# A change to a kernel

A Trainium2 kernel in Tile. Each change is traced through the code before it is run; then its result is given, and at the end why.

## The inputs

From the reference program:

~~~python
D_MODEL = 1024
BATCH = 1
SEQ = 512
DEPTH = 2
A_PATTERNS = ((128, 1), (512, 4), (2048, 16))
A_GROUPS = 3
A_HEADS = 8
A_HEAD_DIM = 64
A_WIDTH = A_HEADS * A_HEAD_DIM
A_BLOCK = 128
M_HEADS = 16
M_Q_LORA = 256
M_KV_LORA = 128
M_NOPE = 64
M_ROPE = 32
M_V = 64
M_WIDTH = M_HEADS * M_V
ROPE_THETA = 10000.0
Q_BLOCK = 128
REL_BUCKETS = 32
REL_MAX_DIST = 2048
N_BIAS_HEADS = A_GROUPS * A_HEADS
EPS = 1e-6
NEG_INF = -1e30
SPLIT_SIZES = (3 * A_GROUPS * A_WIDTH, A_WIDTH, M_Q_LORA, M_KV_LORA, M_ROPE, M_WIDTH, 2 * D_MODEL)
D_IN = sum(SPLIT_SIZES)
SPLIT_IDX = tuple(sum(SPLIT_SIZES[:i + 1]) for i in range(len(SPLIT_SIZES) - 1))
CONV_WIDTH = D_MODEL
CONV_K = 3
POOL_WIDTH = D_MODEL
POOL_GROUPS = 4
POOL_WINDOWS = (2, 4, 8, 16)
N_HEADS = 16
N_KV_HEADS = 4
HEAD_DIM = D_MODEL // N_HEADS
WINDOW = 128
BLOCK = 128
N_BUCKETS = 32
MAX_DISTANCE = 128
N_BRANCHES = 3
D_FF = -(-8 * D_MODEL // (3 * 256)) * 256
NEG_INF_2 = -1e30
Q_WIDTH = N_HEADS * HEAD_DIM
def setup_inputs(seed=0):
    out = dict(first_inputs(seed))
    for name, value in second_inputs(seed + 1).items():
        if name != "x":
            out[name + "_2"] = value
    return out
def setup_inputs(seed=0):
    import zlib
    import numpy as np
    out = dict(_drawn_inputs(seed))
    spreads = {}
    factors = {'b_ada': 8.0,
     'norm_g': 8.0,
     'q_norm_g': 8.0,
     'kv_norm_g': 8.0,
     'final_norm_g': 12.909,
     'pool_scale_2': 15.353,
     'attn_sink_2': 64.0,
     'g_ffn_2': 3.027,
     'g_final_2': 8.057,
     'g_mix_2': 2.85,
     'rel_bias_2': 6.016}
    for name, (base, spread) in spreads.items():
        noise = np.random.default_rng([zlib.crc32(name.encode()), seed]).standard_normal(out[name].shape)
        drawn = base * np.exp(spread * noise) if base else spread * noise
        out[name] = __import__('jax').numpy.asarray(drawn.astype(out[name].dtype))
    for name, factor in factors.items():
        out[name] = (out[name] * factor).astype(out[name].dtype)
    return out
~~~

## The kernel

This version passes the check below. Parts that the changes do not touch are left out, as marked.

~~~python
import numpy as np
import concourse.bacc as bacc
import concourse.bass as bass
import concourse.tile as tile
from concourse import mybir
from concourse.bass_utils import run_bass_kernel_spmd
from concourse.masks import make_identity
F32 = mybir.dt.float32
F32R = mybir.dt.float32r
BF16 = mybir.dt.bfloat16
I32 = mybir.dt.int32
AF = mybir.ActivationFunctionType
ALU = mybir.AluOpType
AX = mybir.AxisListType
P = 128
S = 512
D = 1024
KD = D // P
DEPTH = 2
# ... lines 20 to 29 left out
MM = 3500
MS = 300
BF = 5000
BT = 7000
BM = 7000
# ... lines 35 to 41 stand in the diff
DG = 2000
MG = 2000
FIRST = 24
EPS = 1e-6
AG, AH, AD = 3, 8, 64
AW = AH * AD
MH = 16
MLA_SCALE = 96 ** -0.5
O_Z = 3 * AG * AW
O_CQ = O_Z + AW
# ... lines 52 to 56 left out
B_K, B_V, B_GA, B_GP, B_GT = 5120, 5376, 5632, 6656, 7680
# ... lines 58 to 65 left out
def shape_constants():
    hot1 = np.zeros((33, NT1), np.float32)
# ... lines 68 to 75 left out
    hot2 = np.zeros((33, NT2), np.float32)
# ... lines 77 to 80 left out
    mask = np.zeros((P, 4 * P), np.float32)
    mask[:, 3 * P:] = np.where(np.arange(P)[None, :] <= np.arange(P)[:, None], 0.0, NEG)
    edge = np.ones((4, 16), np.float32)
    for g, w in enumerate(POOL_W):
        for t in range(w // 2):
            edge[g, t] = w / (t + w // 2)
        for t in range(S - w // 2 + 1, S):
            edge[g, 16 - (S - t)] = w / (S - t + w // 2)
    edge = np.broadcast_to(edge.reshape(1, 64), (P, 64))
    inv = (1.0 / np.power(np.float32(10000.0), np.arange(0, 32, 2, dtype=np.float32) / np.float32(32))).astype(np.float32)
    row = np.arange(P)
    freq = np.tile(inv, 8).reshape(P, 1)
    sign = np.where(row % 64 < 32, 1.0, -1.0).reshape(P, 1)
    parity = np.stack([row % 32 < 16, row % 32 >= 16], axis=1)
    small = np.ascontiguousarray(np.concatenate([mask, edge, freq, sign, parity], axis=1), np.float32)
# ... lines 96 to 102 stand in the diff
        self.end = None
def lay_out(get, cols, k0, k1):
    def lay(inputs):
        w = get(inputs)
        w = w[k0 * P:k1 * P][:, cols]
        return w.reshape(k1 - k0, P, -1).transpose(1, 0, 2).reshape(P, -1)
    return lay
class Order:
    def __init__(self):
        self.items, self.now = [], 0.0
    def put(self, it):
        for dep, lag in it.after:
            assert dep.end is not None
            self.now = max(self.now, dep.end + lag)
        self.now += it.cost
        it.end = self.now
        self.items.append(it)
    def add(self, items):
        for it in items:
            self.put(it)
    def weave(self, *streams, hold=0):
        total = [sum(i.cost for i in x) or 1 for x in streams]
        at, done = [0] * len(streams), [0.0] * (len(streams) - 1) + [float(hold)]
        while True:
            best = None
            for k, x in enumerate(streams):
                if at[k] == len(x):
                    continue
                it = x[at[k]]
                if any(dep.end is None for dep, _ in it.after):
                    continue
                wait = max([0.0] + [dep.end + lag - self.now for dep, lag in it.after])
                key = (wait, (done[k] + it.cost / 2) / total[k])
                if best is None or key < best[0]:
                    best = (key, k)
            if best is None:
                assert all(at[k] == len(x) for k, x in enumerate(streams))
                return
            k = best[1]
            it = streams[k][at[k]]
# ... lines 143 to 149 left out
class Kernel:
    RAW, HL, AHEAD = 4, 4, 3
# ... lines 152 to 158 left out
        self.hp = pool("hilo", self.HL)
# ... lines 160 to 168 left out
    def t(self, dt=F32, shape=(P, S)):
        return self.tp.tile(list(shape), dt, tag="t", name=self.name("t"))
    def ps(self):
        return self.psp.tile([P, S], F32, tag="ps", name=self.name("ps"))
    def small(self, n):
        return self.sp.tile([P, n], F32, tag=f"s{n}", name=self.name("sm"))
    def held(self, n, dt=F32, tag=None):
        return self.cp.tile([P, n], dt, tag=tag or f"held{n}", name=self.name("held"))
# ... lines 177 to 179 left out
    def split(self, y, shift=None, factor=None):
        nc = self.nc
        hi, lo = self.t(F32R), self.t(F32R)
        if factor is not None:
            nc.scalar.activation(hi, y, AF.Copy, scale=factor)
            nc.vector.scalar_tensor_tensor(lo, y, factor, hi.bitcast(F32), ALU.mult, ALU.subtract)
        elif shift is None:
            nc.scalar.copy(hi, y)
            nc.vector.tensor_tensor(lo, y, hi.bitcast(F32), ALU.subtract)
        else:
            nc.scalar.activation(hi, y, AF.Identity, bias=shift)
            nc.vector.scalar_tensor_tensor(lo, y, shift, hi.bitcast(F32), ALU.add, ALU.subtract)
        return hi, lo
    def splits(self, ys):
# ... lines 194 to 196 left out
        for hi, y in zip(his, ys):
            nc.scalar.copy(hi, y)
        for hi, lo, y in zip(his, los, ys):
            nc.vector.tensor_tensor(lo, y, hi.bitcast(F32), ALU.subtract)
# ... lines 201 to 206 left out
    def proj(self, get, cols, K, x, evac, m=P, step=8, grain=2, part=slice(0, S)):
        kt, out, box = K // P, [], {}
        for a in range(0, kt, step):
            b = min(kt, a + step)
            for c in range(a, b, grain):
                def fn(tiles, a=a, c=c, d=min(b, c + grain)):
                    if c == 0:
                        box["ps"] = self.ps()
                    if c == a:
                        box["w"], = tiles
                    ps, xs = box["ps"], x()
                    hi, lo = box["w"]
                    for k in range(c, d):
                        s = slice((k - a) * m, (k - a + 1) * m)
                        self.mm3(ps[:m, part], (hi[:, s], lo[:, s]), [v[:, part] for v in xs[k]], k == 0, k == kt - 1)
                    if d == kt:
                        evac(ps)
# ... lines 224 to 241 stand in the diff
                        mm(ps, lhsT=xh, rhs=hi[:, s], start=k == 0, stop=False)
                        mm(ps, lhsT=xl, rhs=hi[:, s], start=False, stop=False)
# ... lines 244 to 268 stand in the diff
        if acc is None:
            acc = self.t()
            nc.scalar.activation(acc, y, AF.Square)
            return acc
        sq = self.t()
        nc.scalar.activation(sq, y, AF.Square)
        (adder or nc.vector).tensor_tensor(acc, acc, sq, ALU.add)
        return acc
    def row_sums(self, acc, m=4):
        ps = self.ps()
        for j in range(m):
            self.nc.tensor.matmul(ps[:, j:j + 1], lhsT=acc[:, j * P:(j + 1) * P], rhs=self.ones[:, 0:1], start=True, stop=True)
        return ps
    def root(self, ps, n, by=None, m=4):
        nc = self.nc
        v, rc, e = (self.small(4)[:, 0:m] for _ in range(3))
        nc.vector.tensor_scalar(v, ps[:, 0:m], 1.0 / n, 0.0 if by is not None else EPS, ALU.mult, ALU.add)
        if by is not None:
            nc.vector.tensor_tensor(v, v, by, ALU.mult)
            nc.vector.tensor_tensor(v, v, by, ALU.mult)
            nc.vector.tensor_scalar(v, v, EPS, None, ALU.add)
        nc.scalar.activation(rc, v, AF.Sqrt)
        nc.vector.reciprocal(rc, rc)
        nc.vector.tensor_tensor(e, rc, rc, ALU.mult)
        nc.vector.tensor_tensor(e, e, v, ALU.mult)
        nc.vector.tensor_scalar(e, e, -0.5, 1.5, ALU.mult, ALU.add)
        nc.vector.tensor_tensor(rc, rc, e, ALU.mult)
        return rc
    def diagonal(self, rc, m=4):
        dg = self.t()[:, 0:m * P]
        self.nc.vector.tensor_tensor(
            dg.rearrange("p (j q) -> p j q", j=m), self.ident.unsqueeze(1).to_broadcast([P, m, P]),
            rc.unsqueeze(2).to_broadcast([P, m, P]), ALU.mult)
        return dg
    def spread(self, dg, out=None):
        if out is None:
            out = self.t()
        n = out.shape[-1]
        ps = self.ps()
        self.nc.tensor.matmul(ps[:, 0:n], lhsT=self.ones, rhs=dg, start=True, stop=True)
        self.nc.scalar.copy(out, ps[:, 0:n])
        return out
    def half_norm_items(self, l, half):
        st, nc = self.st, self.nc
# ... lines 313 to 315 left out
        def root(_):
            st["sums"] = self.diagonal(self.root(st["sums"], D, m=2), 2)
        def spread(_):
            if half == 0:
                st["r"] = self.t()
            self.spread(st.pop("sums"), st["r"][:, hs])
        def tiles(ks):
            def fn(_):
# ... lines 324 to 331 left out
                for k in ks:
                    nc.scalar.activation(st["h"][k][0][:, hs], ys[k], AF.Identity, bias=self.mod[l][:, k:k + 1])
                for k in ks:
                    hi, lo = st["h"][k]
                    nc.vector.scalar_tensor_tensor(lo[:, hs], ys[k], self.mod[l][:, k:k + 1], hi[:, hs].bitcast(F32), ALU.add, ALU.subtract)
                if half and ks[-1] == KD - 1:
                    st.pop("x"), st.pop("r"), st.pop("acc")
            return Item(0, fn)
        return [Item(60, stats), Item(0, root), Item(430, spread)] + [tiles((2 * i, 2 * i + 1)) for i in range(4)]
    def norm_items(self, acc, n, key):
        st = self.st
        def stats(_):
            st[key] = self.row_sums(st.pop(acc))
        def root(_):
            rc = st[key, "column"] = self.root(st[key], n)
            st[key] = self.diagonal(rc)
        def spread(_):
            st[key] = self.spread(st[key])
        a = Item(150, stats)
        b = Item(0, root, after=[(a, 500)])
        return [a, b, Item(860, spread, after=[(b, 3500)])]
    def two_norms_items(self):
        st = self.st
        def stats(_):
            st["r1"], st["r"] = self.row_sums(st.pop("acc")), self.row_sums(st.pop("acc2"))
        def root(_):
            r1 = self.root(st["r1"], D)
            r = self.root(st["r"], D, r1)
            self.nc.vector.tensor_tensor(r, r, r1, ALU.mult)
            st["r", "column"] = r
            st["r"], st["r1"] = self.diagonal(r), self.diagonal(r1)
        def spread(_):
            st["r"], st["r1"] = self.spread(st["r"]), self.spread(st["r1"])
        return [Item(300, stats), Item(0, root), Item(1720, spread)]
    def warm_sqrt(self, _):
        self.nc.scalar.activation(self.small(4), self.ones[:, 0:4], AF.Sqrt)
    def normed(self, y, g, r):
        out = self.t()
        self.nc.vector.scalar_tensor_tensor(out, y, g, r, ALU.mult, ALU.mult)
        return out
# ... lines 372 to 389 stand in the diff
        rows = [rows[:, 528 * i:528 * i + 528] for i in range(4)]
        self.kh = [x[:, 0:S] for x in rows]
# ... lines 392 to 402 stand in the diff
        return s
    def gated(self, out, s, y):
        self.nc.vector.scalar_tensor_tensor(out, s, 1.0, y, ALU.add, ALU.mult)
    def warm(self, n):
        ps = self.ps()
        for _ in range(n):
            self.nc.tensor.matmul(ps, lhsT=self.zeros[:, 0:P], rhs=self.zeros, start=True, stop=True)
    def setup_rest(self, _):
        nc, ap = self.nc, self.ap
        self.sm = self.const(list(ap["small"].shape))
        nc.gpsimd.dma_start(self.sm, ap["small"])
# ... lines 414 to 416 left out
        nc.gpsimd.dma_start(self.sink, ap["sink"].to_broadcast([P, DEPTH * 16]))
        self.pos = self.t(I32)
        nc.gpsimd.dma_start(self.pos, ap["positions"].to_broadcast([P, S]))
    def clear_pads(self, _):
        wide = self.held(D, F32R)
        self.st["nbias"] = self.load_bias2(0)
        self.spare = [wide[:, 0:S], wide[:, S:D], self.held(S, F32R)]
# ... lines 424 to 463 left out
    def bias_load(self, _):
# ... lines 465 to 477 left out
    def bias_tables(self, _):
# ... lines 479 to 485 left out
        self.rows1 = [self.dp.tile([8, P, w], F32, name=f"rows1{g}") for g, w in enumerate((N0, N1, N1))]
        for dst, r0, a, w in zip(self.rows1, (0, 8, 16), (0, N0, N0 + N1), (N0, N1, N1)):
            nc.gpsimd.dma_start(dst, self.dt1[r0:r0 + 8, a:a + w].unsqueeze(1).to_broadcast([8, P, w]))
    def bias_rows2(self, _):
        self.rows2 = self.dp.tile([16, P, NT2], F32, name="rows2")
        self.nc.gpsimd.dma_start(self.rows2, self.dt2.unsqueeze(1).to_broadcast([16, P, NT2]))
    def view(self, ap, offset, dims):
        return bass.AP(ap.tensor, ap.offset + offset, [list(d) for d in dims])
    def load_bias1(self, hp):
        nc = self.nc
        bt = self.bp.tile([P, 1024], F32, tag="bias", name=self.name("bias"))
        for h2 in range(2):
            h = 2 * hp + h2
            o = h2 * 512
            for p in range(4):
                nc.gpsimd.dma_start(bt[32 * p:32 * p + 32, o:o + 256], self.view(self.rows1[0], h * P * N0 + 127 + p * (N0 - 1), [[4 * (N0 - 1), 32], [1, 256]]))
            for g in (1, 2):
                nc.gpsimd.dma_start(bt[:, o + 128 + 128 * g:o + 256 + 128 * g], self.view(self.rows1[g], h * P * N1 + 127, [[N1 - 1, P], [1, P]]))
        return bt
    def load_bias2(self, j):
        nc = self.nc
        bt = self.bp.tile([P, 1024], F32, tag="bias", name=self.name("bias"))
        for h2 in range(2):
            nc.gpsimd.dma_start(bt[:, 384 * h2:384 * h2 + 384], self.view(self.rows2, (2 * j + h2) * P * NT2 + 127, [[NT2 - 1, P], [1, 384]]))
        return bt
    def ada_weights(self, l):
        mod = self.const([P, 24])
# ... lines 513 to 522 stand in the diff
        def lay(j):
            return lambda inputs: inputs["w_ada"][l][:, j * P:(j + 1) * P].T
        order = [j for k in range(8) for j in (8 + k, k)] + list(range(16, 24))
# ... lines 526 to 537 stand in the diff
        if l is not None:
            n //= DEPTH
            a += l * n
        return self.cols[:, a:a + n]
    def first_layer(self, l):
        nc = self.nc
        st = self.st
        get = lambda name: (lambda inputs: inputs[name][l])
        w_in = get("w_in")
        H = lambda: st["h"]
        rng = lambda a, n: slice(a, a + n)
        pv = lambda x: x.rearrange("f (i p) -> f p i", p=4)
        def norm_tile(k):
            def fn(_):
                if k == 0:
                    st["h"] = []
                self.ada_finish(l, slice(k, k + 1))
                y = self.normed(st["x"][k], self.gs[l][:, k:k + 1], st["r"])
# ... lines 556 to 563 stand in the diff
            st[f"cq{i}"] = y
            st["cqa"] = self.square_into(st.get("cqa"), y)
        def ckv_evac(ps):
            y = self.t()
            nc.scalar.copy(y, ps)
            st["ckv"] = y
            st["cka"] = self.square_into(None, y)
        def kr_evac(ps):
# ... lines 572 to 578 left out
        def latent_norm(_):
            r, g = st.pop("rq"), self.col("q_norm_g", l)
            st["cq"] = [self.split(self.normed(st.pop(f"cq{i}"), g[:, i:i + 1], r)) for i in range(2)]
            r = st.pop("rkv")
            st["ckvn"] = [self.split(self.normed(st.pop("ckv"), self.col("kv_norm_g", l), r))]
        kr = np.arange(32) + O_KR
        kr = np.tile(np.concatenate([kr[:16], kr[:16], kr[16:], kr[16:]]), 2)
# ... lines 586 to 592 stand in the diff
            (nc.scalar.copy if i % 2 else nc.vector.tensor_copy)(y, ps)
            st["v"][g, i] = y
        vals = []
        for g in range(AG):
            def x(g=g):
# ... lines 598 to 604 stand in the diff
                o = y.rearrange("f (b p i) -> f b p i", b=4, p=4)
                i = ps.rearrange("f (b i p) -> f b p i", b=4, p=4)
            elif g == 0:
                o, i = y, ps
            else:
                o, i = y.rearrange("f (p i) -> f p i", p=4), pv(ps)
            nc.scalar.activation(o, i, AF.Copy, scale=0.125 if what == 0 else 1.0)
            st["qk", hp, what, g] = y
        def qk(hp):
            out = []
            for g in range(AG):
                for what in range(2):
                    out += self.proj(w_in, rng((what * 3 + g) * AW + hp * P, P), D, H,
# ... lines 618 to 620 left out
            y = self.t()
            self.gated(y, self.sigmoid2(ps), ps)
            st[key] = y
        SEG = ((0, 256), (256, 384), (384, 512))
# ... lines 625 to 631 stand in the diff
                if b == 3:
                    last = l == DEPTH - 1 and hp == 3
                    if not last:
                        st["nbias"] = self.load_bias1((hp + 1) % 4)
                ml = st["ml", hp].rearrange("p (v g h b) -> p v g h b", v=2, g=3, h=2)
                nm = st["nm", hp].rearrange("p (g h b) -> p g h b", g=3, h=2)
                lo = 128 if b == 0 else 0
                seg = lambda g: slice(lo if g == 0 else SEG[g][0], SEG[g][1])
                pss = [self.ps(), self.ps()]
                for g in range(3):
                    q, k = st["qk", hp, 0, g], st["qk", hp, 1, g]
                    ks = slice(max(b - 1, 0) * P if g == 0 else b * P, (b + 1) * P)
                    for h2 in range(2):
                        rows = slice(64 * h2, 64 * h2 + 64)
                        nc.tensor.matmul(pss[h2][:, seg(g)], lhsT=q[rows, b * P:(b + 1) * P], rhs=k[rows, ks], start=True, stop=True)
                pr2 = self.pp.tile([P, 1280], F32, tag="p", name=self.name("p"))
                for h2 in range(2):
                    pr = st["pr", hp][h2, b] = pr2[:, 512 * h2:512 * h2 + 512]
                    for g in range(3):
                        s = seg(g)
                        nc.vector.tensor_tensor_reduce(
                            out=pr[:, s], in0=pss[h2][:, s], in1=st["bias"][:, 512 * h2 + s.start:512 * h2 + s.stop], scale=1.0, scalar=NEG,
                            op0=ALU.add, op1=ALU.max, accum_out=ml[:, 0, g, h2, b:b + 1])
                    nc.vector.tensor_scalar(nm[:, :, h2, b], ml[:, 0, :, h2, b], -1.0, None, ALU.mult)
                    for g in range(3):
                        s = seg(g)
                        nc.scalar.activation(pr[:, s], pr[:, s], AF.Exp, bias=nm[:, g, h2, b:b + 1], accum_out=ml[:, 1, g, h2, b:b + 1])
            return Item(1300, fn)
        def combine(hp):
            v5 = lambda x: x.rearrange("p (v g h b) -> p v g h b", v=2, g=3, h=2)
            v4 = lambda x: x.rearrange("p (g h b) -> p g h b", g=3, h=2)
            def gather(_):
                u = st["u", hp] = self.small(48)
# ... lines 665 to 697 left out
        def scale(hp, b):
            def fn(_):
                cv = st["cf", hp].rearrange("p (g h b) -> p g h b", g=3, h=2)
                lo = 128 if b == 0 else 0
                for h2 in range(2):
                    pr = st["pr", hp][h2, b]
                    for g in range(3):
                        s = slice(lo if g == 0 else SEG[g][0], SEG[g][1])
                        nc.vector.tensor_scalar(pr[:, s], pr[:, s], cv[:, g, h2, b:b + 1], None, ALU.mult)
            return Item(0, fn)
        def turn(hp, h2, b):
            def fn(_):
                pr = st["pr", hp].pop((h2, b))
                lo = 128 if b == 0 else 0
                ps = self.ps()
                for c in range(lo, 512, P):
                    nc.tensor.transpose(ps[:, c:c + P], pr[:, c:c + P], self.ident)
                pt = self.t()
                (nc.scalar.copy if h2 else nc.vector.tensor_copy)(pt[:, lo:], ps[:, lo:])
                st["pt", h2, b] = pt
            return Item(436, fn)
        def mix(hp, b):
            def fn(_):
                if b == 0:
                    st["po"] = self.ps()
                    nc.tensor.matmul(st["po"], lhsT=self.zeros[:, 0:P], rhs=self.zeros, start=True, stop=False)
# ... lines 724 to 727 left out
                for n, (g, blk, c, nat) in enumerate(todo):
                    for h2 in range(2):
                        rows = slice(64 * h2, 64 * h2 + 64)
# ... lines 731 to 736 left out
                    nc.vector.scalar_tensor_tensor(pv(y), po.rearrange("f (p i) -> f p i", p=4), 0.5, pv(st.pop(("z", hp))), ALU.mult, ALU.mult)
                    st["ya", hp] = self.split(y)
                    if hp == 3:
                        st["v"] = {}
# ... lines 741 to 750 stand in the diff
            head = vals[0:3] + nm[0:2] + [vals[3], first[0], nm[2], first[1], nm[3], first[2], nm[4], first[3], nm[5], vals[4], nm[6]]
            head += vals[5:8] + lat[1]
            vals = vals[8:]
        nq, nk = self.norm_items("cqa", 256, "rq"), self.norm_items("cka", 128, "rkv")
# ... lines 755 to 767 stand in the diff
        for hp in range(4):
            gate = self.proj(w_in, rng(O_Z + hp * P, P), D, H, lambda ps, hp=hp: z_evac(ps, ("z", hp)))
            fill += gate
            if hp < 3:
# ... lines 772 to 791 left out
            tm += f[:2] + [t[0, 0], t[1, 0]]
            for b in range(4):
                tm += f[b + 2:b + 3] + ([t[0, b + 1], t[1, b + 1]] if b < 3 else []) + [m[b]]
        self.first_rest(l, sc, tm, fill)
    def mla_values(self, l, half):
        st, nc = self.st, self.nc
        def x():
            hi, lo = st["ckvn"][0]
            return [[(hi[:, i * P:(i + 1) * P], lo[:, i * P:(i + 1) * P])] for i in range(4)]
        def evac(i, ps):
# ... lines 802 to 804 left out
        cols = np.concatenate([np.arange(64) + h * P + 64 for h in range(8 * half, 8 * half + 8)])
        return self.proj_rows(lambda inputs: inputs["w_ukv"][l], cols, 512, 128, x, evac, 1)
    def first_rest(self, l, sc, tm, fill):
        nc, st = self.nc, self.st
        add, weave = self.order.add, self.order.weave
        get = lambda name: (lambda inputs: inputs[name][l])
        w_in = get("w_in")
        H = lambda: st["h"]
        rng = lambda a, n: slice(a, a + n)
# ... lines 814 to 837 left out
        def heads(j):
            out = []
            if j % 2 == 0:
                cols = np.concatenate([np.arange(16) + h * 96 + o for p in (2 * j, 2 * j + 2) for o in (64, 80) for h in (p, p + 1)])
                out += self.proj(get("w_uq"), cols, 256, lambda: st["cq"], lambda ps: rope_evac(ps, j))
            cols = np.concatenate([np.arange(64) + h * 96 for h in (2 * j, 2 * j + 1)])
            out += self.proj(get("w_uq"), cols, 256, lambda: st["cq"], lambda ps: uq_evac(ps, j))
            cols = np.concatenate([np.arange(64) + h * P for h in (2 * j, 2 * j + 1)])
# ... lines 846 to 871 left out
            def fn(_):
                pr, sm = st["p", h], st["st", h]
                nc.vector.reciprocal(sm[:, 12:16], sm[:, 8:12])
                for b in range(4):
                    seg = pr[:, SEG[b]:SEG[b + 1]]
                    nc.vector.tensor_scalar(seg, seg, sm[:, 12 + b:13 + b], None, ALU.mult)
            return Item(0, fn)
        def turn(h, k):
            def fn(_):
                pr = st["p", h]
                ps = self.ps()
                for b in range(k, 4):
                    nc.tensor.transpose(ps[:, b * P:(b + 1) * P], pr[:, SEG[b] + k * P:SEG[b] + (k + 1) * P], self.ident)
                pt = self.t()
                (nc.scalar.copy if (h + k) % 2 else nc.vector.tensor_copy)(pt[:, k * P:], ps[:, k * P:])
                st["pt", h % 2, k] = pt
            return Item(109 * (4 - k), fn)
        def mix(j, k):
            def fn(_):
                if k == 0:
                    st["po"] = self.ps()
                po = st["po"]
                for h2 in range(2):
                    h = 2 * j + h2
                    nc.tensor.matmul(po[64 * h2:64 * h2 + 64, k * P:], lhsT=st["mv", h // 8, k][:, (h % 8) * 64:(h % 8) * 64 + 64],
                                     rhs=st["pt", h2, k][:, k * P:], start=k == 0, stop=k == 3)
                if k == 3:
                    y = self.t()
                    nc.vector.scalar_tensor_tensor(y, po, 0.5, st.pop(("mz", j)), ALU.mult, ALU.mult)
                    st["ym", j] = y
                    st.pop(("p", 2 * j)), st.pop(("p", 2 * j + 1))
# ... lines 903 to 914 left out
        fill, sc, tm = list(mv), [], []
        per = -(-len(out_a) // 6)
        for j in range(8):
# ... lines 918 to 923 left out
            if j == 1:
                vals = self.mla_values(l, 1)
# ... lines 926 to 950 left out
        weave(sc, tm, fill, hold=HOLDM)
# ... lines 952 to 988 left out
        def wo_half(ps, f, half):
# ... lines 990 to 995 left out
            for k in range(max(f - 1, 0), f if f < 7 else 8):
                sq = st["acc"][:, hs] if k == 0 else self.t()[:, hs]
                nc.scalar.activation(sq, st["xr"][k][:, hs], AF.Square)
                if k:
                    (nc.vector if k > 5 else nc.gpsimd).tensor_tensor(st["acc"][:, hs], st["acc"][:, hs], sq, ALU.add)
# ... lines 1001 to 1022 left out
    def ahead(self, x, gname, l, f):
# ... lines 1024 to 1026 left out
    def second_layer(self, l):
        nc, st = self.nc, self.st
        get = lambda name: (lambda inputs: inputs[name][l])
        w_in = get("w_in_2")
        H = lambda: st["h"]
        rng = lambda a, n: slice(a, a + n)
        HN = lambda: st["hn"]
        def norm(gname, wide, more):
            def tiles(ks):
                def fn(_):
                    if ks[0] == 0:
                        st["h"] = []
                    g = self.col(gname, l)
                    ys = [self.normed(st["x"][k], g[:, k:k + 1], st["r"]) for k in ks]
                    st["h"] += self.splits(ys)
                    if ks[-1] == KD - 1 and gname == "g_mix_2":
                        st["xd"] = self.dp.tile([P, KD * S], F32, name=self.name("xd"))
                        for i, x in enumerate(st.pop("x")):
                            nc.sync.dma_start(st["xd"][:, i * S:(i + 1) * S], x)
# ... lines 1046 to 1048 left out
            stats, root, spread = self.two_norms_items() if gname == "g_mix_2" and l == 0 else self.norm_items("acc", D, "r")
# ... lines 1050 to 1053 left out
        def k_evac(ps, i):
            y = self.t()
            nc.vector.tensor_tensor(y, ps, st["r"], ALU.mult)
            for u in range(2):
                n = 2 * i + u
                a, b = slice(64 * u, 64 * u + 64), slice(64 - 64 * u, 128 - 64 * u)
                hi, lo = self.t(F32R), self.spare[n] if n < 3 else self.t(F32R)
# ... lines 1061 to 1065 left out
        def v_evac(i, ps):
            y = self.t()
            nc.scalar.activation(y[:, 0:256], ps, AF.Copy, scale=st["r", "column"][:, i:i + 1])
            st["v", i] = y
# ... lines 1070 to 1087 left out
        vals = self.proj_rows(w_in, rng(B_V, 256), 256, D, rows, v_evac, 4)
        head = norm("g_mix_2", wide, [vals[:1], vals[1:], qp[2], qp[3]])
        LO, HI = (0, 0, 1, 2), (2, 3, 4, 4)
        SEG = (0, 256, 640, 1024, 1280)
        def scores(h, b):
            j, h2 = h // 2, h % 2
            def fn(_):
                if h2 == 0 and b == 0:
                    st["bias"] = st.pop("nbias") if "nbias" in st else self.load_bias2(j)
                if h2 == 1 and b == 3:
                    last = l == DEPTH - 1 and j == 7
# ... lines 1099 to 1108 left out
                qs, ks = slice(b * P, (b + 1) * P), slice(LO[b] * P, HI[b] * P)
# ... lines 1110 to 1123 left out
            def fn(_):
                pr, sm = st["p", h], st["st", h]
                nc.vector.tensor_tensor(sm[:, 12:16], sm[:, 12:16], sm[:, 8:12], ALU.add)
                nc.vector.reciprocal(sm[:, 12:16], sm[:, 12:16])
                for b in range(4):
                    seg = pr[:, SEG[b]:SEG[b + 1]]
                    nc.vector.tensor_scalar(seg, seg, sm[:, 12 + b:13 + b], None, ALU.mult)
            return Item(0, fn)
        def turn(h, k):
            def fn(_):
                pr = st["p", h]
                q0, q1 = max(k - 1, 0), min(k + 2, 4)
                ps = self.ps()
                for b in range(q0, q1):
                    c = SEG[b] + (k - LO[b]) * P
                    nc.tensor.transpose(ps[:, b * P:(b + 1) * P], pr[:, c:c + P], self.ident)
                pt = self.t()
                s = slice(q0 * P, q1 * P)
                (nc.scalar.copy if (h + k) % 2 else nc.vector.tensor_copy)(pt[:, s], ps[:, s])
                st["pt", h % 2, k] = pt
# ... lines 1144 to 1184 left out
        add, weave = self.order.add, self.order.weave
        add(([Item(0, self.clear_pads)] if l == 0 else []) + head)
        fill, sc, tm = [], [], []
# ... lines 1188 to 1210 left out
        weave(sc, tm, fill, hold=HOLDB)
# ... lines 1212 to 1217 left out
            def fn(_):
                st[to] = [self.split(st.pop((key, i))) for i in range(8)]
# ... lines 1220 to 1230 left out
        def u_evac(ps, f):
# ... lines 1232 to 1235 left out
            src, dst, reach = u, a, 1
            while reach < w:
                lo = 2 * reach - 1
                nc.gpsimd.tensor_tensor(dst[:, lo:], src[:, lo:], src[:, lo - reach:528 - reach], ALU.add)
                src, dst, reach = dst, (b if dst is a else a), 2 * reach
# ... lines 1241 to 1248 left out
            def fn(_):
                st["pl", f] = self.split(st["pl", f])
# ... lines 1251 to 1317 left out
            def fn(_):
                y = self.t()
                nc.vector.tensor_tensor(y, st.pop(("ua", f)), st.pop(("sa", f)), ALU.mult)
                st["g", f] = self.split(y)
# ... lines 1322 to 1329 left out
        wide = self.proj_wide(get("w_gu_2"), [0, P, DFF, DFF + P], HN, early)
        more = []
        for e, o in ((gate_ahead, 0), (up_ahead, DFF)):
            more += self.proj(get("w_gu_2"), rng(o + 2 * P, P), D, HN, lambda ps, e=e: e(ps, 2))
        out += [Item(0, drop)] + norm("g_ffn_2", wide, [more[:2], more[2:4], more[4:6], more[6:]])
        half = KF // 2
        for s in range(2):
            for f in range(max(s * half, 3), (s + 1) * half):
                if 3 <= f < 6:
                    out.append(join(f - 3))
                out += self.proj(get("w_gu_2"), rng(f * P, P), D, H, gate_evac)
                out += self.proj(get("w_gu_2"), rng(DFF + f * P, P), D, H, lambda ps, f=f: up_evac(ps, f))
            out += [Item(0, lambda _: st.pop("h"))] if s else []
            for f in range(8):
                out += [Item(0, self.warm_sqrt)] if f == 7 and s else []
                out += self.proj(lambda inputs, s=s: inputs["w_down_2"][l][s * half * P:(s + 1) * half * P], rng(f * P, P), half * P,
                                 lambda s=s: [st["g", s * half + k] for k in range(half)],
                                 lambda ps, f=f, s=s: add_evac(ps, f, s and ("g_mix_2", l + 1)), step=6)
# ... lines 1348 to 1352 left out
    def finish(self):
        st, nc = self.st, self.nc
        def fn(_):
            r = st.pop("r")
            for k in range(KD):
# ... lines 1358 to 1364 stand in the diff
        items = self.order.items
        for l in range(DEPTH):
            self.ada[l] = self.ada_weights(l)
# ... lines 1368 to 1374 stand in the diff
            self.second_layer(l)
        self.finish()
        return items
    def emit(self, items, chunks):
        nc = self.nc
        raw, tiles = {}, {}
        state = {"loaded": 0, "ready": 0, "chunk": -1}
        where = {}
        for c, (off, ws) in enumerate(chunks):
# ... lines 1384 to 1387 left out
        def load(c):
            off, ws = chunks[c]
            n = sum(w.n for w in ws)
            if c < FIRST and c % 10 < 4:
                r = self.pp.tile([P, 1280], F32, tag="p", name=self.name("raw"))
            elif c < FIRST and c % 10 > 7:
                r = self.bp.tile([P, 1024], F32, tag="bias", name=self.name("raw"))
            else:
                r = self.rp.tile([P, 1024], F32, tag="raw", name=self.name("raw"))
            nc.sync.dma_start(r[:, :n], self.view(self.ap["w"], off, [[n, P], [1, n]]))
            raw[c] = r
        def split(c):
            while state["loaded"] < min(len(chunks), max(c + self.RAW, min(c + 10, FIRST))):
                load(state["loaded"])
                state["loaded"] += 1
            n = sum(w.n for w in chunks[c][1])
            src = raw.pop(c)
            if chunks[c][1][0].use is not None:
                for w in chunks[c][1]:
                    o = where[id(w)][1]
                    w.use(src[:, o:o + w.n])
                return
# ... lines 1410 to 1416 stand in the diff
        for it in items:
# ... lines 1418 to 1424 stand in the diff
                split(state["ready"])
                state["ready"] += 1
            it.fn([tiles.pop(id(w)) for w in it.w if w.use is None])
COLS = {}
_at = 0
for _name, _n in (("b_ada", 48), ("norm_g", 16), ("q_norm_g", 4), ("kv_norm_g", 2), ("final_norm_g", 8), ("conv_w_2", 48),
# ... lines 1431 to 1433 left out
def columns(inputs):
    out = []
    for name in COLS:
        a = inputs[name]
        if name == "conv_w_2":
            a = a.reshape(DEPTH, 3, KD, P).transpose(3, 0, 2, 1)
# ... lines 1440 to 1443 left out
def kernel(**inputs):
    from contextlib import ExitStack
    inputs = {k: np.asarray(v) for k, v in inputs.items()}
    hot, small = shape_constants()
    arrays = {
        "x": np.ascontiguousarray(inputs["x"][0].T.reshape(KD, P, S).transpose(1, 0, 2).reshape(P, KD * S)),
# ... lines 1450 to 1454 left out
        "cols": columns(inputs),
        "hot": hot,
        "small": small,
    }
    nc = bacc.Bacc("TRN2", target_bir_lowering=False, num_devices=1)
    ap = {n: nc.dram_tensor(f"in_{n}_dram", a.shape, mybir.dt.from_np(a.dtype), kind="ExternalInput").ap() for n, a in arrays.items()}
    ap["out"] = nc.dram_tensor("out_0_dram", (P, KD * S), F32, kind="ExternalOutput").ap()
    with tile.TileContext(nc) as tc:
        with tc.manual_schedule(), ExitStack() as ctx:
            k = Kernel(nc, tc, ctx, ap)
            items = k.plan()
            chunks, off = [], 0
# ... lines 1467 to 1472 left out
            for at, ws in chunks:
                n = sum(w.n for w in ws)
                part = stream[at:at + P * n].reshape(P, n)
# ... lines 1476 to 1486 left out
~~~

## The check

Each version is built for the chip and then run in the instruction-level simulator with its race detector on. The run must end, and the outputs must be finite and agree with the reference within bounds. A version can fail by a data race, a semaphore race, a deadlock, NaN or inf, wrong values, a read of memory that it has not written, or a refusal by the build. The simulator fills memory that was never written with NaN and refuses most reads of bytes that still belong to an earlier tile. Tile gives a tile its slot at its first write; tiles of one tag take their slots in the order in which the code first writes them, while other ready work may be reordered; a deadlock over slots is found when the kernel is built.

## Change 1, to the kernel above

~~~diff
--- before.py
+++ after.py
@@ -35,7 +35,7 @@
 BS = 900
 HOLDM = 10000
 HOLDB = 6000
-WARM = 40, 8, 8
+WARM = 12, 10, 8, 8
 DQ = 2500
 MQ = 4500
 BQ = 2500
@@ -96,7 +96,7 @@
     return np.concatenate([hot1, hot2], axis=1), small
 class Weight:
     def __init__(self, n, lay, use=None):
-        self.n, self.lay, self.use, self.aside = n, lay, use, False
+        self.n, self.lay, self.use = n, lay, use
 class Item:
     def __init__(self, cost, fn, w=(), after=()):
         self.cost, self.fn, self.w, self.after = cost, fn, tuple(w), list(after)
@@ -224,18 +224,21 @@
                 w = [Weight((b - a) * m, lay_out(get, cols, a, b))] if c == a else []
                 out.append(Item((min(b, c + grain) - c) * 648 * (part.stop - part.start) // S, fn, w))
         return out
-    def proj_rows(self, get, cols, n, K, x, evac, step, blocks=(0, 1, 2, 3)):
+    def proj_rows(self, get, cols, n, K, x, evac, step, blocks=(0, 1, 2, 3), grain=None):
         kt, out, box = K // P, [], {}
-        for a in range(0, kt, step):
-            b = min(kt, a + step)
-            def fn(tiles, a=a, b=b):
-                if a == 0:
+        grain = grain or step
+        for a, c in [(a, c) for a in range(0, kt, step) for c in range(a, min(kt, a + step), grain)]:
+            e, b = min(kt, a + step), min(kt, a + step, c + grain)
+            def fn(tiles, a=a, b=b, c=c):
+                if c == 0:
                     box["ps"] = {i: self.ps() for i in blocks}
-                (hi, lo), = tiles
+                if c == a:
+                    box["w"], = tiles
+                hi, lo = box["w"]
                 xs = x()
                 for i in blocks:
                     ps = box["ps"][i][:, :n]
-                    for k in range(a, b):
+                    for k in range(c, b):
                         s = slice((k - a) * n, (k - a + 1) * n)
                         xh, xl = xs[i][k]
                         mm = self.nc.tensor.matmul
@@ -244,25 +247,29 @@
                         mm(ps, lhsT=xh, rhs=lo[:, s], start=False, stop=k == kt - 1)
                     if b == kt:
                         evac(i, ps)
-            out.append(Item((b - a) * len(blocks) * 648 * n // 512, fn, [Weight((b - a) * n, lay_out(get, cols, a, b))]))
+            w = [Weight((e - a) * n, lay_out(get, cols, a, e))] if c == a else []
+            out.append(Item((b - c) * len(blocks) * 648 * n // 512, fn, w))
         return out
-    def proj_wide(self, get, cols, x, evacs, part=slice(0, S), box=None):
+    def proj_wide(self, get, cols, x, evacs, part=slice(0, S), box=None, grain=2):
         last = part.stop == S
         out, box, n = [], {} if box is None else box, len(evacs)
         cols = np.concatenate([np.arange(a, a + P) if np.ndim(a) == 0 else a for a in cols])
-        for a in range(0, KD, 2):
-            def fn(tiles, a=a):
-                if a == part.start == 0:
+        for a, c in [(a, c) for a in range(0, KD, 2) for c in range(a, a + 2, grain)]:
+            def fn(tiles, a=a, c=c):
+                if c == part.start == 0:
                     box["ps"] = [self.ps() for _ in evacs]
-                (hi, lo), = tiles
+                if c == a:
+                    box["w"], = tiles
+                hi, lo = box["w"]
                 xs = x()
                 for i, ps in enumerate(box["ps"]):
-                    for k in (a, a + 1):
+                    for k in range(c, c + grain):
                         s = slice((k - a) * n * P + i * P, (k - a) * n * P + (i + 1) * P)
                         self.mm3(ps[:, part], (hi[:, s], lo[:, s]), [v[:, part] for v in xs[k]], k == 0, k == KD - 1)
-                    if a == KD - 2 and last:
+                    if c == KD - grain and last:
                         evacs[i](ps)
-            out.append(Item(2 * n * 648 * (part.stop - part.start) // S, fn, [Weight(2 * n * P, lay_out(get, cols, a, a + 2))]))
+            w = [Weight(2 * n * P, lay_out(get, cols, a, a + 2))] if c == a else []
+            out.append(Item(grain * n * 648 * (part.stop - part.start) // S, fn, w))
         return out
     def square_into(self, acc, y, adder=None):
         nc = self.nc
@@ -372,18 +379,20 @@
     def setup(self):
         nc, ap, st = self.nc, self.ap, self.st
         self.cb = self.held(D)
-        nc.sync.dma_start(self.cb, ap["c"].to_broadcast([P, D]))
+        row = [self.t(), self.t()]
+        for i in range(2):
+            nc.sync.dma_start(row[i][0:1, :], ap["c"][:, i * S:i * S + S])
         st["xd"] = ap["x"]
         st["x"] = [self.t() for _ in range(KD)]
         for k, x in enumerate(st["x"]):
             nc.sync.dma_start(x, ap["x"][:, k * S:(k + 1) * S])
-        nc.scalar.activation(self.cb, self.cb, AF.Silu)
         self.cols = self.const(list(ap["cols"].shape))
         nc.gpsimd.dma_start(self.cols, ap["cols"])
         self.ones = self.const([P, P])
         nc.vector.memset(self.ones, 1.0)
         self.zeros = self.const([P, S], BF16)
         nc.vector.memset(self.zeros, 0.0)
+        nc.scalar.activation(self.small(4), self.ones[:, 0:4], AF.Silu)
         self.ident = self.const([P, P])
         make_identity(nc, self.ident)
         rows = self.const([P, 4 * 528])
@@ -392,11 +401,32 @@
         self.pads, self.sums = rows[:2], rows[2:]
         self.npad = 0
         self.warm(WARM[0])
-        acc = None
-        for x in st["x"]:
-            acc = self.square_into(acc, x)
-        st["r"] = self.spread(self.diagonal(self.root(self.row_sums(acc), D)))
-        self.warm(WARM[1])
+        for i in range(2):
+            ps = self.ps()
+            nc.tensor.matmul(ps, lhsT=self.ones[0:1, :], rhs=row[i][0:1, :], start=True, stop=True)
+            nc.scalar.activation(self.cb[:, i * S:i * S + S], ps, AF.Silu)
+        self.warm_sqrt(None)
+        sums = st["r"] = self.ps()
+        nc.tensor.matmul(sums, lhsT=self.zeros[:, 0:P], rhs=self.zeros, start=True, stop=False)
+        sqs = []
+        for k, x in enumerate(st["x"]):
+            sqs.append(self.t())
+            if k < 5:
+                nc.vector.tensor_tensor(sqs[k], x, x, ALU.mult)
+            else:
+                nc.scalar.activation(sqs[k], x, AF.Square)
+        for k, sq in enumerate(sqs):
+            for j in range(4):
+                nc.tensor.matmul(sums[:, j:j + 1], lhsT=sq[:, j * P:(j + 1) * P], rhs=self.ones[:, 0:1], start=False, stop=k == KD - 1)
+    def first_norm(self):
+        st = self.st
+        def root(_):
+            self.warm(WARM[1])
+            st["r"] = self.diagonal(self.root(st["r"], D))
+        def spread(_):
+            st["r"] = self.spread(st["r"])
+            self.warm(WARM[2])
+        return [Item(0, root), Item(0, spread)]
     def sigmoid2(self, ps):
         s = self.t()
         self.nc.scalar.activation(s, ps, AF.Tanh, scale=0.5)
@@ -513,10 +543,6 @@
         self.mod[l] = mod
         def use(raw, j):
             junk = self.t(BF16, [P, D])
-            if l == 0 and j % 2 == 1 and j < 8:
-                self.nc.gpsimd.tensor_tensor(raw, raw, self.cb, ALU.mult)
-                self.nc.scalar.activation(junk, raw, AF.Copy, accum_out=mod[:, j:j + 1])
-                return
             self.nc.vector.tensor_tensor_reduce(
                 out=junk, in0=raw, in1=self.cb, scale=1.0, scalar=0.0,
                 op0=ALU.mult, op1=ALU.add, accum_out=mod[:, j:j + 1])
@@ -526,12 +552,14 @@
         return [Weight(D, lay(j), lambda raw, j=j: use(raw, j)) for j in order]
     def ada_finish(self, l, ks):
         nc, mod, b = self.nc, self.mod[l], self.col("b_ada", l)
+        g = self.col("norm_g", l)
         if ks.start == 0:
             self.gs[l] = self.const([P, 8])
-        gs = self.gs[l][:, ks]
+            nc.vector.scalar_tensor_tensor(self.gs[l], b[:, 8:16], 1.0, g, ALU.add, ALU.mult)
+        gs, tm = self.gs[l][:, ks], self.small(8)[:, ks]
         up = slice(ks.start + 8, ks.stop + 8)
-        nc.vector.scalar_tensor_tensor(gs, mod[:, up], 1.0, b[:, up], ALU.add, ALU.add)
-        nc.vector.tensor_tensor(gs, gs, self.col("norm_g", l)[:, ks], ALU.mult)
+        nc.vector.tensor_tensor(tm, mod[:, up], g[:, ks], ALU.mult)
+        nc.vector.tensor_tensor(gs, gs, tm, ALU.add)
         nc.vector.tensor_tensor(mod[:, ks], mod[:, ks], b[:, ks], ALU.add)
     def col(self, name, l=None):
         a, n = COLS[name]
@@ -556,8 +584,8 @@
                 st["h"].append(self.split(y, self.mod[l][:, k:k + 1]))
                 if k == KD - 1:
                     st.pop("x"), st.pop("r")
-            return Item(0, fn, self.ada[l][2 * k:2 * k + 2] if l == 0 else ())
-        head = [Item(0, self.setup_rest)]
+            return Item(0, fn, self.ada[l][max(2 * k, 1):2 * k + 2] if l == 0 else ())
+        head = []
         def cq_evac(ps, i):
             y = self.t()
             nc.scalar.copy(y, ps)
@@ -586,7 +614,7 @@
         lat, box = [], {}
         for part in [slice(0, S)] if l == 0 else [slice(0, 256), slice(256, S)]:
             lat.append(self.proj_wide(w_in, [O_CQ, O_CQ + P, O_CKV, kr], H,
-                                      [lambda ps, i=i: cq_evac(ps, i) for i in range(2)] + [ckv_evac, kr_evac], part, box))
+                                      [lambda ps, i=i: cq_evac(ps, i) for i in range(2)] + [ckv_evac, kr_evac], part, box, 2 if l else 1))
         st["v"] = {}
         def v_evac(g, i, ps):
             y = self.t()
@@ -598,7 +626,7 @@
                 return [[(hi[:, i * P:(i + 1) * P], lo[:, i * P:(i + 1) * P]) if g == 0 else (pv(hi)[:, i, :], pv(lo)[:, i, :])
                          for hi, lo in st["h"]] for i in range(4)]
             for blocks in ((0, 1), (2, 3)) if l and g == 0 else ((0, 1, 2, 3),):
-                vals += self.proj_rows(w_in, rng((6 + g) * AW, AW), AW, D, x, lambda i, ps, g=g: v_evac(g, i, ps), 2, blocks)
+                vals += self.proj_rows(w_in, rng((6 + g) * AW, AW), AW, D, x, lambda i, ps, g=g: v_evac(g, i, ps), 2, blocks, 2 if l or g else 1)
         def qk_evac(ps, hp, what, g):
             y = self.t()
             if g == 0 and what == 0:
@@ -625,7 +653,7 @@
         def scores(hp, b):
             def fn(_):
                 if b == 0:
-                    st["bias"] = self.load_bias1(hp) if hp == 0 and l == 0 else st.pop("nbias")
+                    st["bias"] = st.pop("nbias")
                     st["ml", hp] = self.small(48)
                     st["nm", hp] = self.small(24)
                     st["pr", hp] = {}
@@ -741,10 +769,14 @@
             return Item(1080, fn)
         add, weave = self.order.add, self.order.weave
         if l == 0:
-            for i in range(4):
-                vals[i].w[0].aside = True
-                head += [norm_tile(2 * i), norm_tile(2 * i + 1), vals[i], lat[0][i]]
-            vals = vals[4:]
+            root, spread = self.first_norm()
+            head = [Item(0, lambda _: None, self.ada[0][0:1]), root, spread]
+            for k in range(KD):
+                head += [norm_tile(k), vals[k], lat[0][k]]
+                if k == 1:
+                    head += [Item(0, self.setup_rest), Item(0, self.bias_load)]
+            head += [Item(1500, self.bias_tables)]
+            vals = vals[KD:]
         else:
             nm = self.half_norm_items(l, 1)
             first = lat[0]
@@ -755,13 +787,11 @@
         ready = Item(0, latent_norm)
         early = [Item(0, self.setup_rope)] if l == 0 else []
         add(head + vals[0:1] + [nq[0], nk[0], nq[1], nk[1]] + early + vals[1:3] + [nq[2], nk[2], ready, Item(0, kr_rope)])
-        if l == 0:
-            add([Item(0, self.bias_load)])
         add(vals[3:])
         first = qk(0)
         add(first[:12])
         if l == 0:
-            add([Item(4500, self.bias_tables)])
+            add([Item(0, lambda _: st.update(nbias=self.load_bias1(0)))])
         add(first[12:])
         done = {0: first[-1]}
         fill, sc, tm = [], [], []
@@ -1358,7 +1388,7 @@
                 y = self.t()
                 (nc.gpsimd if k % 4 == 3 else nc.vector).tensor_tensor(y, st["x"][k], r, ALU.mult)
                 nc.sync.dma_start(self.ap["out"][:, k * S:(k + 1) * S], y)
-        self.order.add([Item(0, lambda _: self.warm(WARM[2]))] + self.norm_items("acc", D, "r") + [Item(0, fn)])
+        self.order.add([Item(0, lambda _: self.warm(WARM[3]))] + self.norm_items("acc", D, "r") + [Item(0, fn)])
     def plan(self):
         self.st, self.mod, self.gs, self.ada = {}, {}, {}, {}
         self.order = Order()
@@ -1368,7 +1398,7 @@
         self.first_layer(0)
         rest = self.ada[0][16:] + self.ada[1]
         for n, w in enumerate(rest):
-            it = items[40 + 8 * n]
+            it = items[60 + 8 * n]
             it.w = it.w + (w,)
         self.first_layer(1)
         for l in range(DEPTH):
@@ -1410,7 +1440,7 @@
             hi = self.hp.tile([P, 1024], F32R, tag="hi", name=self.name("hi"))
             lo = self.hp.tile([P, 1024], F32R, tag="lo", name=self.name("lo"))
             nc.scalar.copy(hi[:, :n], src[:, :n])
-            (nc.gpsimd if chunks[c][1][0].aside else nc.vector).tensor_tensor(lo[:, :n], src[:, :n], hi[:, :n].bitcast(F32), ALU.subtract)
+            nc.vector.tensor_tensor(lo[:, :n], src[:, :n], hi[:, :n].bitcast(F32), ALU.subtract)
             for w in chunks[c][1]:
                 o = where[id(w)][1]
                 tiles[id(w)] = (hi[:, o:o + w.n], lo[:, o:o + w.n])
@@ -1418,7 +1448,7 @@
             last = max([where[id(w)][0] for w in it.w], default=state["chunk"])
             state["chunk"] = last
             ahead, splits = last, 0
-            while ahead + 1 < len(chunks) and splits < (1 if last + 1 < FIRST else self.AHEAD):
+            while ahead + 1 < len(chunks) and splits < (0 if last + 1 < FIRST else self.AHEAD):
                 ahead += 1
                 splits += chunks[ahead][1][0].use is None
             while state["ready"] <= ahead:
~~~

### Trace

1. Hunks in order.
- `WARM` grows to four entries.
- `Weight.aside` is dropped.
- `proj_rows` and `proj_wide` gain `grain`; one weight tile (tags `hi`, `lo`) can now serve two items.
- `setup` loads `c` into two `t` rows, broadcasts it by matmul, and sums squares in one PSUM tile. `first_norm` finishes the norm.
- `use` loses its gpsimd path.
- `ada_finish` refactors the gain, with one more tile of tag `s8`.
- The layer-0 head is reordered, `bias_load` and `bias_tables` move earlier, and `nbias` is preloaded.
- `rest` starts at item 60; the early look-ahead goes from 1 to 0; the `lo` split always runs on VectorE.

2. `WARM = 12, 10, 8, 8`: indices 0, 1, 2 and 3 are used by `setup`, `root`, `spread` and `finish`. All exist. As for `aside`, its printed writer and reader are both removed. The chunk builder is left out, so whether it reads `aside` is not visible.

3. Is the broadcast of `c` right? `row[i][0:1, :]` receives 512 values by DMA on partition 0. The matmul has `lhsT=self.ones[0:1, :]` (K=1, M=128) and a [1, 512] `rhs`, so every output partition gets `c`, one full bank of 2 KiB. Both operands start at partition 0, and only the written row is read. Silu then writes `cb[:, 0:512]` and `cb[:, 512:1024]`, covering all 1024 columns before `use` reads them. `ones` is set by memset earlier in the code. The write is complete.

4. Does the sum of squares accumulate correctly? The zeros matmul over `sums` has `start=True`: it writes 0 to 512 columns and sets their bits on all four quadrants. Afterwards 8 × 4 matmuls run with `start=False`, each adding to column j. The Trainium skill's PSUM page says a matmul without `first_mm` adds where the bit is set. No second `start=True` targets that bank while it is open, because `warm` draws its own tile and two live tiles never share a bank. The PSUM result is read by `root`, `ps[:, 0:m]`, after the last add. VectorE squares for k < 5 read the one SBUF tile `x`, starting at partition 0, as both inputs, so no quadrant differs.

5. Is `st["r"]` of the right kind at each read? `setup` sets it to PSUM, `root` to the diagonal, `spread` to the broadcast tile. The head places `root, spread` before `norm_tile(0)`. Each is in time.

6. Are the ada columns complete? The order is 8, 0, 9, 1, and so on. The empty item takes entry 0 (column 8); `norm_tile(0)` takes `[max(0,1):2]`, entry 1 (column 0); k=3 takes 6:8; k=7 takes 14:16. Together they cover entries 0 to 15 once. `ada_finish`: at `ks.start == 0` all of `gs` becomes (b+1)·g; then mod·g is added per slice. The sum equals (mod + b + 1)·g. `tm` is written in exactly the slice that is read.

7. The grains by hand. For l=0, g=0, `proj_rows` pairs are (0,0), (0,1), (2,2), ..., (6,7). At c=1: a=0, b=2, e=2; the loop covers k=1 and `s` is 512:1024. At c=7, `b == kt` and evac fires. `stop` holds at k=7. `xs[i][k]` needs k+1 entries in `st["h"]`, and `vals[k]` follows `norm_tile(k)`. `proj_wide` with grain 1 evacuates at c=7. For later layers grain 2 gives the earlier loop. `vals[KD:]` removes exactly the 8 items of g=0.

8. PSUM in the head: four tiles for `vals` and four for `lat` are open from k=0 to k=7, eight in all. Norm tiles draw none. `bias_load` at k=1 is printed with cost 0, but its body is left out. `bias_tables` comes after both evacuations, so its matmuls find banks. The head closes on the printed lines.

9. Weight slots: is `HL = 4` enough? Chunks of 1024 columns follow the items: c0 and c1 ada, c2 vals, c3 lat, c4–5 and c6–7 ada, c8 vals, c9 lat, ... c20 vals, c21 lat, c22–23 ada for `norm_tile(7)`. Before c23, `last + 1 < FIRST` gives a look-ahead of 0, so about two weight tiles are held, and at most four as a pair changes. At `norm_tile(7)`, `last` is 23, so 24 < 24 is false and `AHEAD` = 3 splits c24, c25, c26. Tiles of c20 and c21 are still needed by `vals[7]` and `lat[0][7]`. That makes five for four slots.

10. Does the fifth close a cycle? `nc.scalar.copy(hi...)` of c26 needs c20's slot, freed by `vals[7]`, which needs the split of `norm_tile(7)`, whose activation comes after that copy in the code on the same engine. If ScalarE's instructions kept code order this would hang. Under the stated allocation, only first writes of one tag keep the code's order and other ready work may pass. The split writes tag `t`, not `hi`, and its inputs (`y`, `mod`) do not depend on c26, so it can go ahead; `vals[7]` then frees c20 and c26 proceeds. What `tc.manual_schedule()` does to that freedom is not printed, so a real risk remains.

11. Raw loads: `split(c)` fetches up to c+10 while below 24. Any ten consecutive chunks take four `p`, four `raw` and two `bias` slots, as before the change. `load_bias1(0)` comes later than c18 and c19 in the `bias` tag. `scores` pops `nbias`, set after `first[:12]`; at hp=3 of layer 0 it is reloaded for layer 1. `rows1` is written by `bias_tables` earlier in the code.

12. `items[60 + 8 * n]` reaches 308 for n=31. Layer 0 holds the head plus many 4-item projections; the total cannot be formed from printed lines. The added weights have `use`, so `box["w"], = tiles` still receives one element or is skipped. `setup_rest` now runs at k=1; `sm` and `pos` have no printed reader before it.

13. Weighed: values, accumulation bits and column coverage all hold. The riskiest access is the c26 `hi` write at `norm_tile(7)`, closed by `vals[7]` being able to run before it through `st["h"].append(self.split(...))` on another tag. If order were rigid, a deadlock at build would be the first fault. The likelier forecast is a pass, with deadlock the runner-up.

Verdict before the run: it passes the check (chance of passing: 60 in 100).

### Result

The version deadlocked.

~~~text
DeadlockException: Deadlock detected!
Tile hi151_625 (needed by I-627, InstTensorCopy from kernel.py::1442) is waiting for a slot of tag 'hi' of pool 'hilo' (bufs=4); all of that tag's slots are held by hi135_569, hi138_587, hi145_613, hi148_619.
Tile raw173_705 (needed by I-706, InstDMACopy from kernel.py::1427) is waiting for a slot of tag 'raw' of pool 'raw' (bufs=4); all of that tag's slots are held by raw142_607, raw144_611, raw147_617, raw150_623.
If the tiles on a line above must be live at the same time, raise bufs= for their tag or give some of them another tag.
  line 1492, in kernel: with tile.TileContext(nc) as tc:
~~~

## Trying a fix

Step 9 found this: hi135, hi138, hi145 and hi148 are c20, c21, c24 and c25, and hi151 is c26, the fifth. Step 10's escape failed. raw173 (c30) queues behind raw142 (c26). The look-ahead must stay zero through `last` = 23.

~~~diff
--- before.py
+++ after.py
@@ -1449,5 +1449,5 @@
             state["chunk"] = last
             ahead, splits = last, 0
-            while ahead + 1 < len(chunks) and splits < (0 if last + 1 < FIRST else self.AHEAD):
+            while ahead + 1 < len(chunks) and splits < (0 if last < FIRST else self.AHEAD):
                 ahead += 1
                 splits += chunks[ahead][1][0].use is None
~~~

At `norm_tile(7)` nothing past c23 is split, so `vals[7]` and `lat[0][7]` are emitted before c24 to c27 take slots; four tiles then fit `HL` = 4, and c26 waits only on earlier readers. Raw loads stay at four per tag. The risk is a later fault hidden by this one, likely in the left-out bodies of `bias_load` or `bias_tables`, or in the bounds on values. Chance of passing: 82 in 100.

The patched version stopped with an error in the simulator.

~~~text
RuntimeError: I-188: start=False matmul into ps24_141 outside an open accumulation group in that PSUM bank (none started, already stopped, or the data belongs to another group): missing start=True?
~~~

### A second try, on top of the first

The deadlock of the first try is gone; another fault that it hid now shows, in `setup`. Tile ps24_141 is `sums`, taking number 141. The zeros matmul that opens its group is I-142, the eight squares with their tiles take 143 to 158, and the 32 column matmuls take 159 to 190. At k = 7, column 0 is I-187 and column 1 is I-188. With `stop=k == KD - 1` I-187 already closes the group of the bank, so I-188, `start=False`, finds none open. The change set this off by its one group over four columns. Step 4 followed the bits alone, not the stop. Only the last of the 32 may stop; a new start would clear the bank's bits, so only the stop moves.

~~~diff
--- before.py
+++ after.py
@@ -418,5 +418,5 @@
         for k, sq in enumerate(sqs):
             for j in range(4):
-                nc.tensor.matmul(sums[:, j:j + 1], lhsT=sq[:, j * P:(j + 1) * P], rhs=self.ones[:, 0:1], start=False, stop=k == KD - 1)
+                nc.tensor.matmul(sums[:, j:j + 1], lhsT=sq[:, j * P:(j + 1) * P], rhs=self.ones[:, 0:1], start=False, stop=k == KD - 1 and j == 3)
     def first_norm(self):
         st = self.st
~~~

I-142 opens the group and only I-190 closes it, so all 32 adds fall inside it, and `root` reads after that. The printed `mix` with `stop=k == 3` likewise stops on part of the columns it then reads whole. The values do not change. What remains is a fault in later code that neither run reached, such as the moved bias items; that keeps the chance below certainty. Chance of passing: 86 in 100.

The patched version passed the check.

The deadlock is cured by the look-ahead line, the `start=False` refusal by the moved stop, which alters no sum; neither was run on a chip. The Trainium skill's PSUM page states that the flag for the last matmul has no observable effect on hardware, so the moved stop only quiets the simulator's check. The chunk builder is left out, so c20 to c30 are inferred from the order of the weights; the tile numbers in the message agree with them. "must stay zero through `last` = 23" is too strict: c24 and c25 would fit beside c20 and c21, and that overlap is given up. A larger `HL` is another place, if space allows. "four per tag" is false for `bias`: two. No other hunk was tested alone.

## Why change 1 failed

A tile keeps its slot until its last reader, so where the last readers of the carried tiles depend on work behind the waiting copy on its engine, the tiles carried over, the item's own tiles and the splits run ahead must fit `HL`. The `emit` loop and the slots message show this. Earlier, each weight tile of `proj_rows` and `proj_wide` served one item, so none was carried over the boundary.

Behind the second error: in the simulator's check, after a stop, a `start=False` matmul on the same partitions of the bank finds no open group without a new start. The printed `mix` with `stop=k == 3` stops rows 0 to 63 before its `start=False` matmul on rows 64 to 127, and it passes. Formerly `row_sums` started and stopped every column itself.

On a chip. The build stops while the instructions are being ordered, so no program exists and nothing reaches a chip.

The trace in hindsight. Step 9 counted correctly: "That makes five for four slots." Step 10 then found the very cycle and dropped it with "The split writes tag `t`, not `hi`, ... so it can go ahead". It assumed that ScalarE work may pass a copy waiting for a slot, although the kernel is built under `tc.manual_schedule()`, whose effect no step could show. The step itself noted that a risk remained.

The printed `emit` loop calls `split(state["ready"])` before `it.fn`, so the waiting copy precedes the activation on which its release depends. Step 13 repeats the error by calling the access "closed".

Step 11's ten-chunk count covers only chunks below `FIRST`; from c24 on all loads use `raw`, which it did not follow, though the raw stall is a consequence.

Step 4 wrote "each adding to column j" and step 13 let the accumulation bits settle the matter. Neither asked which of the four matmuls at the last k ends the group; the patched version ends it at column 3.

To carry over. When a weight tile starts to serve two items, add up, at each item, the tiles carried over, the item's own tiles and the splits run ahead, and compare the sum with the pool's slots. Under `tc.manual_schedule()`, do not count on later work of the same engine passing a write that waits for a slot. When several columns share one accumulation group, let only its last matmul on the same partitions stop.
